# A change to a kernel

A Trainium2 kernel in raw Bass. Each change is traced through the code before it is run; then its result is given, and at the end why.

## The inputs

From the reference program:

~~~python
D_MODEL = 1024
BATCH = 1
SEQ = 2048
DEPTH = 1
HEAD_DIM = 64
ATTN_GROUPS = ((128, 1), (512, 4), (2048, 16))
N_ATTN_GROUPS = len(ATTN_GROUPS)
HEADS_PER_GROUP = 8
N_ATTN_HEADS = N_ATTN_GROUPS * HEADS_PER_GROUP
ATTN_OUT_WIDTH = HEADS_PER_GROUP * HEAD_DIM
QKV_WIDTH = 3 * N_ATTN_HEADS * HEAD_DIM
BLOCK = 128
REL_BUCKETS = 32
REL_MAX_DIST = 2048
SSM_WIDTH = D_MODEL // 2
SSM_GROUP = 16
SSM_GROUPS = SSM_WIDTH // SSM_GROUP
SSM_STATE = 64
IN_WIDTH = QKV_WIDTH + SSM_WIDTH + 2 * D_MODEL
N_EXPERTS = 32
TOP_K = 4
D_FF = D_MODEL
SWIGLU_LIMIT = 7.0
SWIGLU_ALPHA = 1.702
EPS = 1e-6
kernel_name = "hybrid_dilated_attn_s5_moe_block"
~~~

The reference program's inputs, by name, type and shape:

~~~text
x: float32 [1, 2048, 1024]
g_mix: float32 [1, 1024]
w_in: float32 [1, 1024, 7168]
q_gain: float32 [1, 3, 64]
k_gain: float32 [1, 3, 64]
rel_bias: float32 [32, 24]
ssm_a_re: float32 [1, 32, 64]
ssm_a_im: float32 [1, 32, 64]
ssm_log_dt: float32 [1, 32]
ssm_b_re: float32 [1, 32, 64, 16]
ssm_b_im: float32 [1, 32, 64, 16]
ssm_c_re: float32 [1, 32, 16, 64]
ssm_c_im: float32 [1, 32, 16, 64]
ssm_d: float32 [1, 512]
w_glu: float32 [1, 512, 512]
b_glu: float32 [1, 512]
w_attn_proj: float32 [1, 512, 1024]
w_ssm_proj: float32 [1, 512, 1024]
w_out: float32 [1, 1024, 1024]
g_ffn: float32 [1, 1024]
w_router: float32 [1, 1024, 32]
b_router: float32 [1, 32]
w_gate_up: float32 [1, 32, 1024, 2048]
b_gate_up: float32 [1, 32, 2048]
w_down: float32 [1, 32, 1024, 1024]
b_down: float32 [1, 32, 1024]
~~~

## The kernel

This version passes the check below. Parts that the changes do not touch are left out, as marked.

~~~python
import math
from contextlib import ExitStack
import numpy as np
import concourse.bass as bass
from concourse import mybir
ALU = mybir.AluOpType
ACT = mybir.ActivationFunctionType
AX = mybir.AxisListType
F32 = mybir.dt.float32
F32R = mybir.dt.float32r
I32 = mybir.dt.int32
U32 = mybir.dt.uint32
ds = bass.ds
P = 128
D = 1024
KD = D // P
S = 2048
NT = S // P
DH = 64
GROUPS = ((128, 1), (512, 4), (2048, 16))
HG = 8
AW = HG * DH
NFT = AW // P
# ... lines 24 to 30 left out
STEPS_W = 384
RW = DH + 2
SW = 512
SG, SC, SN = 32, 16, 64
PAIRS = SG // 2
# ... lines 36 to 52 left out
class Tools:
# ... lines 54 to 57 left out
    def sb(self, name, shape, dt=F32):
        return self.ctx.enter_context(self.nc.sbuf_tensor(f"{self.tag}_{name}", list(shape), dt))
# ... lines 60 to 77 left out
    def sems(self, names):
        return [self.sem(n) for n in names.split()]
class Steps:
    def __init__(self, eng, sem, base=0):
        self.eng, self.sem, self.base, self.n = eng, sem, base, 0
# ... lines 83 to 91 left out
def make_constants(nc, ident, upper, ones):
    with ExitStack() as ctx:
        t_ = Tools(nc, ctx, "cst")
        filled, made = t_.sems("filled made")
# ... lines 96 to 107 left out
def project(nc, x, g_row, w_in, ident, ssm, rel_bias, onehot, prm, rho, s5_d, rows_d, rep_d, u_d, qkv_d, gate_d,
# ... lines 109 to 119 left out
    BP = 4
# ... lines 121 to 187 left out
]
# ... lines 189 to 213 left out
    with ExitStack() as ctx:
        t_ = Tools(nc, ctx, "prj")
# ... lines 216 to 237 left out
        u_lead, map_lead = t_.sems("u_lead map_lead")
        (g_in, ss_ready, ms_ready, rms_ready, rstd_ready, h_ready, turned, high_ready, low_ready, wh_ready, wl_ready,
         w_free, mm, act_done, dve_done, gated, q_done, summed, sq_ready, hss_ready, hrms_ready,
         hrstd_ready, eps_ready) = t_.sems(
            "g_in ss_ready ms_ready rms_ready rstd_ready h_ready turned high_ready low_ready wh_ready wl_ready "
            "w_free mm act_done dve_done gated q_done summed sq_ready hss_ready hrms_ready hrstd_ready eps_ready")
        (sum_in, sum_step, sum_ready, sum_out, comb_ready, comb_out, a12_out, blk_step, blk_sum, blk_high,
         blk_ready) = t_.sems("sum_in sum_step sum_ready sum_out comb_ready comb_out a12_out blk_step blk_sum blk_high blk_ready")
        tab_out = [t_.sem(f"tab_out{z}") for z in range(2)]
        zeroed, pads_out = t_.sems("zeroed pads_out")
        (prm_in, dt_ready, step, decay_known, rho_ready, tab_ready, hot_in, negated, rows_mm, rows_saved,
         rows_out, rep_out) = t_.sems("prm_in dt_ready step decay_known rho_ready tab_ready hot_in negated rows_mm rows_saved "
                             "rows_out rep_out")
        cpad_out = [t_.sem(f"cpad_out{z}") for z in range(2)]
        (c_in, step_p, blocks_ready, cpad_ready, inm_ready, in_turned, first_mm, inT_saved, first_saved, inT_out,
         first_out, step_f) = t_.sems("c_in step_p blocks_ready cpad_ready inm_ready in_turned first_mm inT_saved first_saved inT_out "
# ... lines 254 to 268 left out
        rows = [t[0:HG, at:at + STEPS_W] for t, at in ((xt[2], 0), (xt[2], 512), (gb, 0))]
# ... lines 270 to 297 left out
        with nc.Block(no_gpsimd_drain=True) as block:
            @block.gpsimd
            def _(pool):
# ... lines 301 to 303 left out
                def weight_sums(k):
# ... lines 305 to 307 left out
                    pool.tensor_tensor(b12, b22, b12, ALU.subtract).then_inc(sum_ready, 1)
                    go_sum(pool.tensor_tensor(b22, b22, b11, ALU.subtract))
                    pool.tensor_tensor(b21, b21, b22, ALU.subtract).then_inc(sum_ready, 1)
                def row_sums(n):
# ... lines 312 to 315 left out
                    pool.tensor_tensor(z[:, hi], xl[:, lo], xu[:, lo], ALU.subtract).then_inc(comb_ready, 1)
                    pool.wait_ge(comb_ready, 4 * n + 2)
                    pool.tensor_tensor(xu[:, lo], z[:, lo], xl[:, lo], ALU.subtract).then_inc(comb_ready, 1)
                    pool.wait_ge(comb_ready, 4 * n + 3)
                    pool.wait_ge(a12_out, 16 * n + 16)
                    pool.tensor_tensor(xl[:, hi], xl[:, hi], xu[:, lo], ALU.subtract).then_inc(comb_ready, 1)
# ... lines 322 to 364 left out
            def _(sp):
# ... lines 366 to 456 left out
                def store_rows():
                    sp.wait_ge(rows_saved, NG)
                    for g in range(NG):
                        sp.dma_start(rows_d[g * HG:(g + 1) * HG, :], rows[g]).then_inc(rows_out, 16)
# ... lines 461 to 619 left out
            def _(act):
# ... lines 621 to 633 left out
                def high(i):
# ... lines 635 to 638 left out
                    act.activation(ah[o][:, :, j * P:(j + 1) * P], pt[i % 2][:, :].rearrange("p (k n) -> p k n", k=KH),
                                   ACT.Copy).then_inc(high_ready, 1)
                def split(s):
# ... lines 642 to 648 left out
                    act.activation(wh[:, s % RING, :], raw[s % RAW], ACT.Copy).then_inc(wh_ready, 1)
                def sum_high(n):
                    o, kks = SUMMED[n // 2][0], slice(n % 2 * 2, n % 2 * 2 + 2)
                    act.wait_ge(blk_sum, n + 1)
                    act.activation(ah[o][:, kks, :], place(xt[n % 2], 0, KH // 2, CH), ACT.Copy).then_inc(blk_high, 1)
                def leave(g):
# ... lines 655 to 657 left out
                    if g in out_of:
# ... lines 659 to 661 left out
                        act.activation(ot[e % OR][:, :], bank(g)[:, :],
                                       ACT.Sigmoid if outs[e][1] == GATE else ACT.Copy).then_inc(act_done, 1)
                    else:
                        if before_u[g]:
                            act.wait_ge(dve_done, before_u[g])
                        act.activation(u_of(g)[:, :], bank(g)[:, :], ACT.Copy).then_inc(act_done, 1)
# ... lines 668 to 705 left out
                def head_roots(g):
                    if g in out_of and out_of[g] in q_no:
# ... lines 708 to 711 left out
                        act.activation(hrms[:, i % 2, :], hss[:, i % 2, :], ACT.Sqrt, bias=eps[:, :],
                                       scale=1.0 / DH).then_inc(hrms_ready, 1)
# ... lines 714 to 726 left out
                for g in range(NSTEP + 4):
# ... lines 728 to 756 left out
                    if g == MAPS + 6:
                        act.wait_ge(decay_known, 1)
                        act.activation(rho[:, :], lre, ACT.Exp, scale=float(TS)).then_inc(rho_ready, 1)
            @block.vector
            def _(dve):
# ... lines 762 to 780 left out
                def low(i):
# ... lines 782 to 784 left out
                    tt(al[o][part], pt[i % 2][:, :].rearrange("p (k n) -> p k n", k=KH), ah[o][part].bitcast(F32),
                       ALU.subtract).then_inc(low_ready, 1)
                def split(s):
                    dve.wait_ge(wh_ready, s + 1)
                    tt(wl[:, s % RING, :], raw[s % RAW], wh[:, s % RING, :].bitcast(F32), ALU.subtract).then_inc(
# ... lines 790 to 816 left out
                def sum_op(n):
# ... lines 818 to 833 left out
                    else:
                        dve.wait_ge(blk_high, 2 * (n // 8) + part + 1)
                        tt(al[o][:, kks, :], whole, hi(o), ALU.subtract).then_inc(blk_ready, 1)
# ... lines 837 to 969 left out
                def bias_rows():
                    for g in range(NG):
                        dve.wait_ge(rows_mm, g + 1)
                        dve.tensor_copy(rows[g], pt[g % 2][0:HG, 0:STEPS_W]).then_inc(rows_saved, 1)
                def blocks(p):
                    for h in range(2):
                        rows, cols = slice(SN * h, SN * (h + 1)), slice(SC * h, SC * (h + 1))
                        dve.tensor_copy(bblk[p % 2][rows, 0, cols], br[rows, p, :]).then_inc(blocks_ready, 1)
                        tsc(bblk[p % 2][rows, 1, cols], bi[rows, p, :], -1.0, None, ALU.mult).then_inc(blocks_ready, 1)
# ... lines 979 to 1052 left out
def s5(nc, u_d, ident, rho, s5_d, y_out, loads, early, rows0):
    tab_d, cpad_d, inT_d, first_d = s5_d
    BP = 4
    NB = PAIRS // BP
# ... lines 1057 to 1059 left out
    with ExitStack() as ctx:
        t_ = Tools(nc, ctx, "s5")
# ... lines 1062 to 1081 left out
        next_in, half_ordered = t_.sems("next_in half_ordered")
        tok_in = [None] + [t_.sem(f"tok_in{f}") for f in range(1, NB)]
        tab_in, map_in, cpad_in, f_in, y_stored = ([t_.sem(f"{n}{z}") for z in range(2)] for n in (
            "tab_in", "map_in", "cpad_in", "f_in", "y_stored"))
        (ordered, zeroed, u_turned, u8_ready, x_mm, x_saved, step_v, rotated, scanned, st_ready, y_mm, y_saved, o_turned,
         o_saved) = t_.sems(
            "ordered zeroed u_turned u8_ready x_mm x_saved step_v rotated scanned st_ready y_mm y_saved o_turned "
            "o_saved")
        with nc.Block(no_gpsimd_drain=True) as block:
            @block.sync
            def _(sp):
# ... lines 1093 to 1112 left out
                def load_outputs(b):
                    q = slice(b * BP, (b + 1) * BP)
# ... lines 1115 to 1122 left out
                def store(b):
                    sp.wait_ge(o_saved, 4 * (b + 1))
# ... lines 1125 to 1132 left out
                for b in range(2, NB):
                    load_maps(b)
                for b in range(2, NB):
# ... lines 1136 to 1141 left out
                for b in range(NB):
                    store(b)
                sp.wait_ge(next_in, 16 * len(loads))
                for z in range(2):
                    sp.wait_ge(y_stored[z], 16 * NB // 2)
            @block.gpsimd
            def _(pool):
# ... lines 1149 to 1162 left out
                for b in range(1, NB):
                    order(b)
            @block.tensor
            def _(pe):
# ... lines 1167 to 1179 left out
                def chunk_states(p):
# ... lines 1181 to 1191 left out
                    for r in range(2):
                        for h in range(2):
                            rows = slice(SN * h, SN * (h + 1))
                            for k in range(KT):
                                last = pe.matmul(ps_x[q // 2][rows, q % 2, r, :], inT[b % 2][q][:, k, r, rows],
# ... lines 1197 to 1227 left out
                def turn_outputs(b):
                    pe.wait_ge(y_saved, BP * b + BP)
                    for n in range(4):
                        i = 4 * b + n
                        if i >= 2:
                            pe.wait_ge(o_saved, i - 1)
# ... lines 1234 to 1238 left out
                for b in range(NB):
# ... lines 1240 to 1242 left out
                    if b + 2 < NB:
                        forward(b + 2)
                turn_outputs(NB - 1)
            @block.scalar
            def _(act):
                def save_inputs(p):
# ... lines 1249 to 1252 left out
                    act.activation(u8[b % 2][:, q, :, :, :].rearrange("p h k n -> p (h k) n"), ps_t[:, :, :],
                                   ACT.Copy).then_inc(u8_ready, 1)
                def save_states(b, n):
# ... lines 1256 to 1258 left out
                    act.activation(xs[:, 2 * n:2 * n + 2, :, :], ps_x[n][:, :, :, :], ACT.Copy).then_inc(x_saved, 1)
# ... lines 1260 to 1273 left out
                for b in range(NB):
                    save_outputs(b)
                    if b + 2 < NB:
                        forward(b + 2)
            @block.vector
            def _(dve):
                tt, stt = dve.tensor_tensor, dve.scalar_tensor_tensor
                go = Steps(dve, step_v)
                def scan(b):
                    z = b % 2
                    ct, sn = tab[z][:, 0, :, :], tab[z][:, 1, :, :]
                    q = slice(b * BP, (b + 1) * BP)
# ... lines 1286 to 1297 left out
                    go(tt(z_in[:, 1, :, :], rt[2], rt[3], ALU.subtract))
# ... lines 1299 to 1307 left out
                    for h in range(2):
                        rows = slice(SN * h, SN * (h + 1))
                        tt(st[z][rows, h, 0, :, 1:], rt[0][rows, :, 0:n], rt[1][rows, :, 0:n], ALU.subtract)
                        last = stt(st[z][rows, h, 1, :, 1:], rt[2][rows, :, 0:n], -1.0, rt[3][rows, :, 0:n], ALU.mult,
                                   ALU.subtract)
# ... lines 1313 to 1316 left out
                def save_yT(b):
                    if b >= 2:
                        dve.wait_ge(y_stored[b % 2], 16 * (b // 2))
                    for n in range(4):
                        i = 4 * b + n
                        dve.wait_ge(o_turned, i + 1)
                        dve.tensor_copy(yT[b % 2][:, :].rearrange("p (n j) -> p j n", j=TS)[:, 4 * n:4 * n + 4, :],
                                        ps_o[i % 2][:, :, :]).then_inc(o_saved, 1)
                for b in range(2):
                    scan(b)
                for b in range(NB):
                    if b + 2 < NB:
                        scan(b + 2)
                    save_yT(b)
def bucket_onehot():
    hot = np.zeros((BUCKETS + 1, len(GROUPS), STEPS_W), np.float32)
    exact = BUCKETS // 2
    for g, (window, dilation) in enumerate(GROUPS):
        steps = 2 * P - 1 - np.arange(STEPS_W)
        inside = (steps >= 0) & (steps <= window // dilation)
        dist = np.clip(steps, 0, None) * dilation
        far = exact + (np.log(np.maximum(dist, 1).astype(np.float32) / exact) / np.log(MAX_DIST / exact)
                       * (BUCKETS - exact)).astype(np.int32)
        bucket = np.where(dist < exact, dist, np.minimum(far, BUCKETS - 1))
        hot[bucket[inside], g, np.nonzero(inside)[0]] = 1.0
        hot[BUCKETS, g] = np.where(inside, 0.0, MASKED)
    return hot
def shifted_bias(rep_d, g):
# ... lines 1345 to 1351 stand in the diff
    blocks += [(2, r, 16, True) for r in range(16)]
    NBL = len(blocks)
    PB = HG // 2
    NU = NBL * PB
    with ExitStack() as ctx:
        t_ = Tools(nc, ctx, "att")
        bias = [early[:, :].rearrange("p (h s) -> p h s", h=HG)]
# ... lines 1359 to 1367 stand in the diff
        raw = [t_.sb(f"raw{r}", [P, 2 * AW]) for r in range(PR)]
        sb = [t_.ps(f"s{z}", (P, 2, 2 * P)) for z in range(3)]
        tb = [t_.ps(f"t{z}", (P, 2, 2 * P)) for z in range(2)]
        ob = [t_.ps(f"o{z}") for z in range(2)]
        qk = t_.ps("qk", (P, NFT, P))
        blk_in = [t_.sem(f"blk_in{r}") for r in range(NB)]
# ... lines 1374 to 1387 stand in the diff
                def load(n):
                    g, row, step, _ = blocks[n]
                    if n >= NB:
                        sp.wait_ge(pv_mm, PB * (n - NB + 2))
                    sp.dma_start(blk[n % NB][:, :, :], qkv_d[g, row:row + (P - 1) * step + 1:step, :, :]).then_inc(
                        blk_in[n % NB], 16)
                def load_bias(g):
                    sp.dma_start(bias[g][:, :, :], shifted_bias(rep_d, g)).then_inc(bias_in[g], 16)
                for n in range(1, NB - 1):
                    load(n)
                for g in range(1, len(GROUPS)):
                    load_bias(g)
                for n in range(NBL):
                    if n + NB - 1 < NBL:
                        load(n + NB - 1)
                    if n % 2 == 0 and n // 2 < len(pieces):
                        r = n // 2
                        if r >= PR:
                            sp.wait_ge(low, r - PR + 1)
                        sp.dma_start(raw[r % PR][:, :], pieces[r][0]).then_inc(raw_in[r % PR], 16)
                    if n == NT + 1:
                        sp.wait_ge(s_read, 2 * PB * NT)
                        sp.dma_start(early[:, :].rearrange("p (k n) -> p k n", n=CH), y_src).then_inc(y0_in, 16)
                    g, row, step, _ = blocks[n]
                    sp.wait_ge(o_saved, n + 1)
                    sp.dma_start(att_d[g, row:row + (P - 1) * step + 1:step, :],
                                 ao[n % AO][:, :, :].rearrange("p h w -> p (h w)")).then_inc(ao_out[n % AO], 16)
                sp.wait_ge(y0_in, 16)
                for z in range(AO):
# ... lines 1417 to 1431 stand in the diff
                        pool.wait_ge(raw_in[r % PR], 16 * (r // PR) + 16)
# ... lines 1433 to 1444 stand in the diff
                def turn_k(n):
                    pe.wait_ge(q_ready, 2 * n + 2)
                    for f in range(NFT):
                        last = pe.transpose(qk[:, f, :], blk[n % NB][:, 1, f * P:(f + 1) * P], ident[:, :])
                    last.then_inc(k_turned, 1)
                def scores(u):
# ... lines 1451 to 1464 stand in the diff
                    pe.wait_ge(p_ready, 2 * u + 2)
                    if u >= 2:
                        pe.wait_ge(pt_ready, u - 1)
                    for e in range(2):
                        for k in range(first(n) // P, 2):
                            last = pe.transpose(tb[u % 2][:, e, k * P:(k + 1) * P], pp[u % 3][:, e, k * P:(k + 1) * P],
                                                ident[:, :])
                    last.then_inc(t_mm, 1)
                def values(u):
                    n, j = divmod(u, PB)
                    k0 = first(n) // P
                    pe.wait_ge(pt_ready, u + 1)
                    if j == 0 and n >= 2:
                        pe.wait_ge(o_saved, n - 1)
                    for e in range(2):
                        cols = slice((2 * j + e) * DH, (2 * j + e + 1) * DH)
                        for k in range(k0, 2):
                            last = pe.matmul(ob[n % 2][:, cols], ppT[u % 3][:, e, k * P:(k + 1) * P],
                                             blk[(n - 1 + k) % NB][:, 2, cols], start=(k == k0), stop=(k == 1))
                    last.then_inc(pv_mm, 1)
                turn_q(0)
                turn_k(0)
                for step in range(NU + 3):
                    n, j = divmod(step, PB)
                    if step < NU:
                        scores(step)
                    if n + 1 < NBL:
                        if j == 0:
                            turn_q(n + 1)
                        elif j == 2:
                            turn_k(n + 1)
                    if 0 <= step - 2 < NU:
                        turn_p(step - 2)
                    if 0 <= step - 3:
# ... lines 1499 to 1510 stand in the diff
                    for e in range(2):
                        h = 2 * j + e
                        act.wait_ge(s_read, 2 * u + e + 1)
                        if e == 0 and u >= 3:
                            act.wait_ge(t_mm, u - 2)
                        act.activation(pp[u % 3][:, e, off:], sc[u % 3][:, e, off:], ACT.Exp, bias=ao[n % AO][:, h, DH:DH + 1],
                                       scale=-1.0, accum_out=ao[n % AO][:, h, DH + 1:DH + 2]).then_inc(p_ready, 1)
                def save_o(n):
                    act.wait_ge(pv_mm, PB * (n + 1))
# ... lines 1520 to 1530 stand in the diff
            @block.vector
            def _(dve):
# ... lines 1533 to 1543 stand in the diff
                    if j == 0 and n and blocks[n][0] != blocks[n - 1][0]:
                        dve.wait_ge(bias_in[blocks[n][0]], 16)
                    if j == 0 and n >= AO:
                        dve.wait_ge(ao_out[n % AO], 16 * (n // AO))
                    dve.wait_ge(s_mm, u + 1)
                    if u >= 3:
                        dve.wait_ge(p_ready, 2 * (u - 3) + 2)
                    for e in range(2):
                        h = 2 * j + e
                        dve.tensor_tensor_reduce(sc[u % 3][:, e, off:], sb[u % 3][:, e, off:],
                                                 bias[blocks[n][0]][:, h, off:], 1.0, MASKED, ALU.add, ALU.min,
                                                 ao[n % AO][:, h, DH:DH + 1]).then_inc(s_read, 1)
                def save_p(u):
                    off = first(u // PB)
                    dve.wait_ge(t_mm, u + 1)
# ... lines 1559 to 1573 stand in the diff
    NG = len(GROUPS)
    COMBINE_AT, TURN_AT, SPLIT_AT = ((2, 3, 4, 5), (0, 1, 3, 4)), ((3, 4, 5, 6), (1, 3, 4, 5)), (1, 0)
    GLU_AT = {2: (0, 1), 4: (2, 3)}
    GATED_AT, LOAD_AT = (3, 5), ((2, 3, 4, 5), (1, 2, 4, 5))
    GR, MR, OB = 3, 3, 4
    with ExitStack() as ctx:
        t_ = Tools(nc, ctx, "mix")
        ring = [t_.sb(f"ring{r}", [P, 2, CH]) for r in range(GR)]
        gh, gl, wsh, wsl, wah, wal = weights
        a_at, c_at, m_at = KA * CH, KA * CH + 2 * NG * HG * RW, KA * CH + 2 * NG * HG * RW + 2 * AW
        y = early[:, :].rearrange("p (k n) -> p k n", k=KA)
        yh, yl, ah, al = ([t_.sb(f"{n}{z}", [P, KA, CH], F32R) for z in range(2)] for n in ("yh", "yl", "ah", "al"))
        sg = [spare[:, z * CH:(z + 1) * CH] for z in range(2)]
        mx = [rows0[:, r * CH:(r + 1) * CH] for r in range(MR)]
        tb = [t_.sb(f"tb{z}", [P, CH]) for z in range(2)]
        bg = t_.sb("bg", [P, KA])
        a = [[spare[:, a_at + n * HG * RW:a_at + (n + 1) * HG * RW].rearrange("p (h w) -> p h w", h=HG)
              for n in range(z * NG, (z + 1) * NG)] for z in range(2)]
        low, den, rden = ([spare[:, at + z * HG:at + (z + 1) * HG] for z in range(2)]
                          for at in (2 * CH + 2 * HG * n for n in range(3)))
        dif, wgt, part = ([spare[:, at + z * NG * HG:at + (z + 1) * NG * HG].rearrange("p (g h) -> p g h", g=NG)
                           for z in range(2)] for at in (2 * CH + 6 * HG + 2 * NG * HG * n for n in range(3)))
        comb, (m1, m2) = ([spare[:, at + n * AW:at + (n + 1) * AW] for n in range(2)] for at in (c_at, m_at))
        pg = [t_.ps(f"g{z}") for z in range(2)]
        pt = [t_.ps(f"t{z}", (P, NFT, P)) for z in range(2)]
# ... lines 1599 to 1602 left out
        (bg_in, y_in, yh_ready, yl_ready, glu_mm, sig, gated, y2h_ready, y2l_ready, step, added,
         dif_ready, w_ready, combined, turned, ah_ready, al_ready, mm, weighed_a, weighed_b, mx_ready, wo_in) = t_.sems(
            "bg_in y_in yh_ready yl_ready glu_mm sig gated y2h_ready y2l_ready step added "
            "dif_ready w_ready combined turned ah_ready al_ready mm weighed_a weighed_b mx_ready wo_in")
        with nc.Block(no_gpsimd_drain=True) as block:
            @block.sync
            def _(sp):
# ... lines 1610 to 1639 left out
                for c in range(NCH):
                    for o in range(NO):
# ... lines 1642 to 1649 left out
                        if c == NCH - 1 and o < 4:
# ... lines 1651 to 1653 left out
                            sp.dma_start(spare[:, 2 * o * D:2 * (o + 1) * D],
# ... lines 1655 to 1666 left out
            def _(pe):
                def turn(n):
# ... lines 1669 to 1671 left out
                    for f in range(NFT):
                        last = pe.transpose(pt[n % 2][:, f, :], comb[n % 2][:, f * P:(f + 1) * P], ident[:, :])
                    last.then_inc(turned, 1)
                def glu(c, parts):
                    z = c % 2
                    for f in parts:
                        if KA * c + f >= 2:
                            pe.wait_ge(sig, KA * c + f - 1)
                        for k in range(KA):
                            if f == 0:
                                pe.wait_ge(yl_ready, KA * c + k + 1)
                            for w, x in ((gh, yh), (gh, yl), (gl, yh)):
                                last = pe.matmul(pg[f % 2][:, :], w[:, k, f * P:(f + 1) * P], x[z][:, k, :],
                                                 start=(k == 0 and w is gh and x is yh), stop=(k == KA - 1 and w is gl))
                        last.then_inc(glu_mm, 1)
                def product(c, o, j):
# ... lines 1688 to 1694 left out
                    for k in range(KA):
                        if o == 0 and j == 0:
                            pe.wait_ge(y2l_ready, KA * c + k + 1)
                        for w, x in ((wh, xh), (wh, xl), (wl, xh)):
                            last = pe.matmul(po[b][:, :], w[:, k, o * P:(o + 1) * P], x[z][:, k, :],
                                             start=(k == 0 and w is wh and x is xh), stop=(k == KA - 1 and w is wl))
# ... lines 1701 to 1719 left out
            def _(act):
                def split_y(c):
# ... lines 1722 to 1725 left out
                    for k in range(KA):
                        act.activation(yh[c % 2][:, k, :], y[:, k, :], ACT.Copy).then_inc(yh_ready, 1)
# ... lines 1728 to 1732 left out
                def split_gated(c):
                    act.wait_ge(glu_mm, KA * c + KA)
                    for k in range(KA):
                        act.wait_ge(gated, KA * c + k + 1)
                        act.activation(yh[c % 2][:, k, :], y[:, k, :], ACT.Copy).then_inc(y2h_ready, 1)
# ... lines 1738 to 1742 left out
                def save(n):
                    act.wait_ge(turned, n + 1)
                    act.activation(ah[n // NBLK % 2][:, :, n % NBLK * P:(n % NBLK + 1) * P], pt[n % 2][:, :, :],
                                   ACT.Copy).then_inc(ah_ready, 1)
# ... lines 1747 to 1790 left out
            def _(dve):
                tt = dve.tensor_tensor
                def split_y(c):
                    for k in range(KA):
                        dve.wait_ge(yh_ready, KA * c + k + 1)
                        tt(yl[c % 2][:, k, :], y[:, k, :], yh[c % 2][:, k, :].bitcast(F32), ALU.subtract).then_inc(yl_ready, 1)
# ... lines 1797 to 1799 left out
                def split_gated(c):
                    for k in range(KA):
                        dve.wait_ge(y2h_ready, KA * c + k + 1)
                        tt(yl[c % 2][:, k, :], y[:, k, :], yh[c % 2][:, k, :].bitcast(F32), ALU.subtract).then_inc(
                            y2l_ready, 1)
                chain = Steps(dve, step)
                def compare(n):
                    z = n % 2
                    dve.wait_ge(a_in[z], 16 * NG * (n // 2) + 16 * NG)
                    m = [x[:, :, DH] for x in a[z]]
                    chain(tt(low[z][:, :], m[0], m[1], ALU.min))
                    chain(tt(low[z][:, :], low[z][:, :], m[2], ALU.min))
                    for g in range(NG):
                        last = tt(dif[z][:, g, :], low[z][:, :], m[g], ALU.subtract)
                    last.then_inc(dif_ready, 1)
                def combine(n):
                    z = n % 2
                    dve.wait_ge(w_ready, n + 1)
                    for g in range(NG):
                        last = tt(part[z][:, g, :], wgt[z][:, g, :], a[z][g][:, :, DH + 1], ALU.mult)
# ... lines 1820 to 1836 left out
                def save(n):
# ... lines 1838 to 1840 left out
                    tt(al[z][part_], pt[n % 2][:, :, :], ah[z][part_].bitcast(F32), ALU.subtract).then_inc(al_ready, 1)
# ... lines 1842 to 1900 left out
def route(nc, x, mixed_d, w, early, g_row, w_router, b_router, ident, upper, ones, acc_d, h2_d, slots_d,
          table_d):
    with ExitStack() as ctx:
        t_ = Tools(nc, ctx, "rt")
# ... lines 1905 to 1913 left out
        ss, ms, rms, rstd, top, nbest, esum, resum, tok = (t_.sb(n, [P, 1]) for n in (
            "ss", "ms", "rms", "rstd", "top", "nbest", "esum", "resum", "tok"))
# ... lines 1916 to 1926 left out
        both, upto, before, above = (t_.sb(n, [P, NK, NE]) for n in ("both", "upto", "before", "above"))
        row, ei, nth, kind, own, later, whole, at, pair = (t_.sb(n, [P, 1]) for n in (
# ... lines 1929 to 1939 left out
        (wh_ready, wl_ready, mh_ready, ml_ready, c_in, iot, mm, x1_ready, step, ms_ready, rms_ready, h2_ready, turned, h2T_ready, lg_mm, ex_in,
         ex_ready, mask_ready, rank_mm, rank_read, pay_ready, pay_free, sc_out, cnt_mm, fin, tab_out) = t_.sems(
            "wh_ready wl_ready mh_ready ml_ready c_in iot mm x1_ready step ms_ready rms_ready h2_ready turned h2T_ready lg_mm ex_in "
            "ex_ready mask_ready rank_mm rank_read pay_ready pay_free sc_out cnt_mm fin tab_out")
        rows = lambda ap, t: ap[ds(t * P, P), :]
        with nc.Block(no_gpsimd_drain=True) as block:
            @block.sync
            def _(sp):
                def load(t, z):
                    sp.dma_start(mt[z][:, :].rearrange("p (k n) -> p k n", k=KD),
                                 mixed_d[:, :, ds(t * P, P)]).then_inc(x_in[z], 16)
                    sp.dma_start(xt[z][:, :], rows(x, t)).then_inc(x_in[z], 16)
# ... lines 1952 to 1961 left out
            def _(act):
# ... lines 1963 to 1966 left out
                def normalise(t, z):
                    act.wait_ge(ms_ready, t + 1)
                    act.activation(rms[:, :], ms[:, :], ACT.Sqrt).then_inc(rms_ready, 1)
                    act.dma_start(rows(acc_d, t), x1[z][:, :]).then_inc(x1_out[z], 16)
                    act.wait_ge(h2_ready, t + 3)
                    act.dma_start(rows(h2_d, t), h2[z][:, :]).then_inc(h2_out[z], 16)
                def save(t):
                    for h in range(2):
# ... lines 1975 to 1977 left out
                        act.activation(h2T[:, 4 * h:4 * h + 4, :], pt[h][:, :].rearrange("p (k n) -> p k n", k=4),
                                       ACT.Copy).then_inc(h2T_ready, 1)
# ... lines 1980 to 1983 left out
                def split(t, i, z, first=False):
# ... lines 1985 to 1988 left out
                    act.activation(mh[z][:, :], mt[z][:, :], ACT.Copy).then_inc(mh_ready, 1)
# ... lines 1990 to 1996 left out
                for k in range(KD):
                    act.activation(wh[:, k, :], w[:, k, :], ACT.Copy).then_inc(wh_ready, 1)
# ... lines 1999 to 2100 left out
            def _(dve):
# ... lines 2102 to 2124 left out
                def split(t, z):
                    dve.wait_ge(mh_ready, t + 1)
                    tt(ml[z][:, :], mt[z][:, :], mh[z][:, :].bitcast(F32), ALU.subtract).then_inc(ml_ready, 1)
# ... lines 2128 to 2162 left out
                for k in range(KD):
                    dve.wait_ge(wh_ready, k + 1)
                    tt(wl[:, k, :], w[:, k, :], wh[:, k, :], ALU.subtract).then_inc(wl_ready, 1)
# ... lines 2166 to 2230 left out
def experts(nc, ident, w_gu, b_gu, w_down, b_down, h2_d, acc_d, slots_d, table_d):
# ... lines 2232 to 2234 left out
    with ExitStack() as ctx:
        t_ = Tools(nc, ctx, "ex")
# ... lines 2237 to 2254 left out
        own = t_.sb("own", [P, 1])
# ... lines 2256 to 2260 left out
        (tab_in, sl0_in, b_in, bd_in, wgh_ready, wgl_ready, wdh_ready, wdl_ready, gu_mm, down_mm, gu_read, act_ready, gate_read, sig,
         part_ready, lower, prod, at_step, turned, xh_ready, xl_ready, sl_in, g_in, cur_ready, b_ready, y_ready, y_scaled, y_out,
         y_free, pos_ready, lim_in, inside_ready, rows_in, rows_high, rows_split, own_ready, chosen_ready) = t_.sems(
# ... lines 2264 to 2289 left out
        with nc.Block() as block:
# ... lines 2291 to 2337 left out
            def _(pool):
# ... lines 2339 to 2364 left out
                def tile(i, size):
# ... lines 2366 to 2376 left out
                    pool.tensor_copy(own[:, :], lim[:, 0:1]).then_inc(own_ready, 1)
                    stop_until(pool, own_ready, i + 1, tick)
                    pool.tensor_scalar(chosen[:, :], lane[:, :], own[:, :], None, ALU.is_equal).then_inc(chosen_ready, 1)
# ... lines 2380 to 2499 left out
            def _(act):
                act.wait_ge(rows_in, 32)
                act.activation(biases_[0:2 * NE, :], bd[0:2 * NE, :], ACT.Copy).then_inc(rows_high, 1)
                ends = numbers(act)
                def split_gate_up(i, f, free=None):
# ... lines 2505 to 2507 left out
                    act.activation(flat(wgh[f % 2][:, :, :, :]), flat(wg[f % RAW][:, :, :, :]), ACT.Copy).then_inc(
                        wgh_ready, 1)
                def split_down(i, f, free=None):
# ... lines 2511 to 2513 left out
                    act.activation(wdh[f % 2][:, :], wd[f % RAW][:, :], ACT.Copy).then_inc(wdh_ready, 1)
                def save_x(i, nb, size=LARGE):
                    for b in range(nb):
                        g, h = divmod(b, 2)
                        act.wait_ge(turned, B6 * i + b + 1)
                        act.activation(xh[:, 4 * h:4 * h + 4, g * P:(g + 1) * P],
                                       turn_bank(b, size)[:, :].rearrange("p (k n) -> p k n", k=4),
                                       ACT.Copy).then_inc(xh_ready, counts_for(b, nb))
                def scale(done, g, ng):
                    act.wait_ge(cur_ready, done + 1)
                    act.wait_ge(y_ready, done * B6 + (2 * g + 2 if g < ng - 1 else B6))
                    act.activation(y[:, g, :], y[:, g, :], ACT.Copy, scale=cur[:, g, 1:2].bitcast(F32)).then_inc(
                        y_scaled, 1 if g < ng - 1 else 1 + G3 - ng)
                def weigh(i, size):
# ... lines 2528 to 2530 left out
                    for b in range(4):
                        g, h = divmod(b, 2)
                        m = P // 2 if stacked(g, size) else P
                        last = act.activation(y[0:m, g, h * 512:(h + 1) * 512], down[b][0:m, :], ACT.Copy,
                                              scale=cur[0:m, g, 1:2].bitcast(F32))
# ... lines 2536 to 2580 left out
            def _(dve):
# ... lines 2582 to 2584 left out
                tt(biases_[NE:2 * NE, :], bd[NE:2 * NE, :], biases_[NE:2 * NE, :].bitcast(F32),
                   ALU.subtract).then_inc(rows_split, 1)
# ... lines 2587 to 2589 left out
                def split_gate_up(s, z, r):
                    dve.wait_ge(wgh_ready, s + 1)
                    tt(flat(wgl[z][:, :, :, :]), flat(wg[r][:, :, :, :]), flat(wgh[z][:, :, :, :]).bitcast(F32),
                       ALU.subtract).then_inc(wgl_ready, 1)
                def split_down(s, z, r):
                    dve.wait_ge(wdh_ready, s + 1)
                    tt(wdl[z][:, :], wd[r][:, :], wdh[z][:, :].bitcast(F32), ALU.subtract).then_inc(wdl_ready, 1)
# ... lines 2597 to 2600 left out
                def save_x(i, nb, size=LARGE):
                    for b in range(nb):
# ... lines 2603 to 2605 left out
                        tt(xl[part], turn_bank(b, size)[:, :].rearrange("p (k n) -> p k n", k=4), xh[part].bitcast(F32),
                           ALU.subtract).then_inc(xl_ready, counts_for(b, nb))
                def tile(i, size):
# ... lines 2609 to 2616 left out
                    for f in range(NF):
# ... lines 2618 to 2639 left out
                        if stacked(nb // 2 - 1, size):
                            for a, b, t, c in ((0, tail, atl, 0), (tail, size, ath, P // 2)):
                                tt(t[z][:, a + c:b + c], at[z][:, a:b], ath[z][:, a:b].bitcast(F32),
                                   ALU.subtract).then_inc(act_ready, 1)
                        else:
                            tt(atl[z][:, w], at[z][:, w], ath[z][:, w].bitcast(F32), ALU.subtract).then_inc(act_ready, 2)
# ... lines 2646 to 2689 left out
def hybrid_layer(nc, a, acc_d):
# ... lines 2691 to 2707 left out
    with ExitStack() as outer:
# ... lines 2709 to 2711 left out
        with ExitStack() as over:
# ... lines 2713 to 2721 left out
            gains = [pt.sb(f"gain{n}", [P, len(GROUPS)]) for n in "qk"]
# ... lines 2723 to 2727 left out
            spare = Tools(nc, over, "wo").sb("spare", [P, KD * D])
            with ExitStack() as ctx:
# ... lines 2730 to 2733 left out
                pieces = [(a["w_glu"][:, k:k + 2, :].rearrange("p k n -> p (k n)"),
# ... lines 2735 to 2786 left out
~~~

## The check

Each version is built for the chip and then run in the instruction-level simulator with its race detector on. The run must end, and the outputs must be finite and agree with the reference within bounds. A version can fail by a data race, a semaphore race, a deadlock, NaN or inf, wrong values, a read of memory that it has not written, or a refusal by the build. The simulator fills memory that was never written with NaN and refuses most reads of bytes that still belong to an earlier tile.

## Change 1, to the kernel above

~~~diff
--- before.py
+++ after.py
@@ -1345,7 +1345,7 @@
     return bass.AP(rep_d.tensor, rep_d.offset + g * HG * STEPS_W + P - 1,
                    [[len(GROUPS) * HG * STEPS_W - 1, P], [STEPS_W, HG], [1, 2 * P]])
 def attention(nc, qkv_d, gains, rep_d, ident, pieces, spare, early, rows0, y_src, att_d):
-    NB, PR = 6, 3
+    NB, PR, KR = 6, 1, 3
     AO = 4
     blocks = [(0, b * P, 1, b == 0) for b in range(NT)]
     blocks += [(1, b * 4 * P + r, 4, b == 0) for r in range(4) for b in range(NT // 4)]
@@ -1359,9 +1359,11 @@
         bias += [t_.sb(f"bias{g}", [P, HG, 2 * P]) for g in range(1, len(GROUPS))]
         blk = [rows0[:, :].rearrange("p (i n) -> p i n", i=3)]
         blk += [spare[:, r * 3 * AW:(r + 1) * 3 * AW].rearrange("p (i n) -> p i n", i=3) for r in range(NB - 1)]
-        qz = [t_.sb(f"qz{z}", [P, HG, P]) for z in range(2)]
-        kT = [t_.sb(f"kT{z}", [P, NFT, 2 * P]) for z in range(2)]
-        sc = [t_.sb(f"sc{z}", [P, 2, 2 * P]) for z in range(3)]
+        qT = [t_.sb(f"qT{z}", [P, HG, P], F32R) for z in range(2)]
+        qh, ql = ([t[:, i * NFT:(i + 1) * NFT, :] for t in qT] for i in range(2))
+        kh, kl = ([t_.sb(f"{n}{r}", [P, NFT, 2, P], F32R) for r in range(KR)] for n in ("kh", "kl"))
+        sc = [t_.sb(f"sc{z}", [P, 2, 2 * P]) for z in range(2)]
+        sc += [spare[:, (NB - 1) * 3 * AW:].rearrange("p (e n) -> p e n", e=2)]
         pp = [t_.sb(f"pp{z}", [P, 2, 2 * P]) for z in range(3)]
         ppT = [t_.sb(f"ppT{z}", [P, 2, 2 * P]) for z in range(3)]
         ao = [t_.sb(f"ao{z}", [P, HG, RW]) for z in range(AO)]
@@ -1374,14 +1376,11 @@
         ao_out = [t_.sem(f"ao_out{z}") for z in range(AO)]
         raw_in = [t_.sem(f"raw_in{r}") for r in range(PR)]
         bias_in = [t_.sem(f"bias_in{g}") for g in range(len(GROUPS))]
-        (y0_in, gain_ready, high, low, zeros, q_turned, q_ready, k_turned, k_ready, k_kept, s_mm, s_read, p_ready, t_mm, pt_ready, pv_mm,
-         o_saved) = t_.sems("y0_in gain_ready high low zeros q_turned q_ready k_turned k_ready k_kept s_mm s_read p_ready t_mm "
+        (y0_in, gain_ready, high, low, zeros, q_turned, q_high, q_ready, k_turned, k_high, k_ready, s_mm, s_read, p_ready, t_mm, pt_ready, pv_mm,
+         o_saved) = t_.sems("y0_in gain_ready high low zeros q_turned q_high q_ready k_turned k_high k_ready s_mm s_read p_ready t_mm "
                             "pt_ready pv_mm o_saved")
         def first(n):
             return P if blocks[n][3] else 0
-        def goes_on(n):
-            return n < NBL and not blocks[n][3]
-        kept = [sum(goes_on(m + 1) for m in range(n)) for n in range(NBL + 1)]
         with nc.Block(no_gpsimd_drain=True) as block:
             @block.sync
             def _(sp):
@@ -1417,15 +1416,11 @@
                     sp.wait_ge(ao_out[z], 16 * len(range(z, NBL, AO)))
             @block.gpsimd
             def _(pool):
-                for z in range(2):
-                    pool.memset(qz[z][:, :, :], 0.0).then_inc(zeros, 1)
+                for r in range(KR):
+                    for t in (kh[r], kl[r]):
+                        pool.memset(t[:, :, :, :].bitcast(F32), 0.0).then_inc(zeros, 1)
                 t_.clear_used(pool)
                 for n in range(NBL):
-                    if goes_on(n + 1):
-                        pool.wait_ge(k_ready, n + 1)
-                        if n:
-                            pool.wait_ge(s_mm, PB * n)
-                        pool.tensor_copy(kT[(n + 1) % 2][:, :, 0:P], kT[n % 2][:, :, P:2 * P]).then_inc(k_kept, 1)
                     if n % 2 and n // 2 < len(pieces):
                         r = n // 2
                         _, h, l = pieces[r]
@@ -1433,12 +1428,13 @@
                         pool.tensor_copy(h, raw[r % PR][:, :]).then_inc(high, 1)
                         pool.wait_ge(high, r + 1)
                         pool.tensor_tensor(l, raw[r % PR][:, :], h.bitcast(F32), ALU.subtract).then_inc(low, 1)
+                pool.wait_ge(low, len(pieces))
             @block.tensor
             def _(pe):
                 def turn_q(n):
                     if n:
                         pe.wait_ge(blk_in[n % NB], 16 * (n // NB) + (16 if n % NB else 0))
-                        pe.wait_ge(k_ready, n)
+                        pe.wait_ge(k_ready, 2 * n)
                     for f in range(NFT):
                         last = pe.transpose(qk[:, f, :], blk[n % NB][:, 0, f * P:(f + 1) * P], ident[:, :])
                     last.then_inc(q_turned, 1)
@@ -1451,14 +1447,14 @@
                     n, j = divmod(u, PB)
                     off = first(n)
                     if j == 0:
-                        pe.wait_ge(k_ready, n + 1)
-                        if not off:
-                            pe.wait_ge(k_kept, kept[n])
+                        pe.wait_ge(k_ready, 2 * n + 2)
                     if u >= 3:
                         pe.wait_ge(s_read, 2 * (u - 3) + 2)
-                    for e in range(2):
-                        last = pe.matmul(sb[u % 3][:, e, off:], qz[n % 2][:, 2 * j + e, :], kT[n % 2][:, j, off:],
-                                         start=True, stop=True)
+                    for k in range(off // P, 2):
+                        own = (n - 1 + k) % KR
+                        for q, t in ((qh, kh), (qh, kl), (ql, kh)):
+                            last = pe.matmul(sb[u % 3][:, :, k * P:(k + 1) * P], q[n % 2][:, j, :], t[own][:, j, :, :],
+                                             start=(q is qh and t is kh), stop=(q is ql))
                     last.then_inc(s_mm, 1)
                 def turn_p(u):
                     n = u // PB
@@ -1499,12 +1495,19 @@
                         values(step - 3)
             @block.scalar
             def _(act):
-                act.wait_ge(zeros, 2)
+                act.wait_ge(gain_ready, 1)
                 def save_q(n):
                     act.wait_ge(q_turned, n + 1)
+                    act.activation(qh[n % 2], qk[:, :, :], ACT.Copy).then_inc(q_high, 1)
+                def save_k(n):
+                    g = blocks[n][0]
+                    act.wait_ge(k_turned, n + 1)
+                    if n < KR:
+                        act.wait_ge(zeros, 2 * n + 2)
                     for e in range(2):
                         rows = slice(DH * e, DH * e + DH)
-                        act.activation(qz[n % 2][rows, e:HG:2, :], qk[rows, :, :], ACT.Copy).then_inc(q_ready, 1)
+                        act.activation(kh[n % KR][rows, :, e, :], qk[rows, :, :], ACT.Copy,
+                                       scale=gains[1][rows, g:g + 1]).then_inc(k_high, 1)
                 def probabilities(u):
                     n, j = divmod(u, PB)
                     off = first(n)
@@ -1520,11 +1523,14 @@
                     act.activation(ao[n % AO][:, :, 0:DH], ob[n % 2][:, :].rearrange("p (h d) -> p h d", h=HG),
                                    ACT.Copy).then_inc(o_saved, 1)
                 save_q(0)
+                save_k(0)
                 for u in range(NU):
                     n, j = divmod(u, PB)
-                    probabilities(u)
                     if j == 0 and n + 1 < NBL:
                         save_q(n + 1)
+                    if j == 2 and n + 1 < NBL:
+                        save_k(n + 1)
+                    probabilities(u)
                     if j == 3 and n:
                         save_o(n - 1)
                 save_o(NBL - 1)
@@ -1533,11 +1539,17 @@
                 dve.scalar_tensor_tensor(gains[1][:, :], gains[0][:, :], -(DH ** -0.5), gains[1][:, :], ALU.mult,
                                          ALU.mult).then_inc(gain_ready, 1)
                 dve.wait_ge(gain_ready, 1)
-                def save_k(n):
+                def low_q(n):
+                    dve.wait_ge(q_high, n + 1)
+                    dve.tensor_tensor(ql[n % 2], qk[:, :, :], qh[n % 2].bitcast(F32), ALU.subtract).then_inc(q_ready, 2)
+                def low_k(n):
                     g = blocks[n][0]
-                    dve.wait_ge(k_turned, n + 1)
-                    dve.tensor_scalar(kT[n % 2][:, :, P:2 * P], qk[:, :, :], gains[1][:, g:g + 1], None,
-                                      ALU.mult).then_inc(k_ready, 1)
+                    for e in range(2):
+                        rows = slice(DH * e, DH * e + DH)
+                        dve.wait_ge(k_high, 2 * n + e + 1)
+                        dve.scalar_tensor_tensor(kl[n % KR][rows, :, e, :], qk[rows, :, :], gains[1][rows, g:g + 1],
+                                                 kh[n % KR][rows, :, e, :].bitcast(F32), ALU.mult,
+                                                 ALU.subtract).then_inc(k_ready, 1)
                 def add_bias(u):
                     n, j = divmod(u, PB)
                     off = first(n)
@@ -1559,15 +1571,18 @@
                     if u >= 3:
                         dve.wait_ge(pv_mm, u - 2)
                     dve.tensor_copy(ppT[u % 3][:, :, off:], tb[u % 2][:, :, off:]).then_inc(pt_ready, 1)
-                save_k(0)
+                low_q(0)
+                low_k(0)
                 for step in range(NU + 2):
                     n, j = divmod(step, PB)
                     if step < NU:
                         add_bias(step)
-                    if j == 2 and n + 1 < NBL:
-                        save_k(n + 1)
                     if step >= 2:
                         save_p(step - 2)
+                    if j == 0 and n + 1 < NBL:
+                        low_q(n + 1)
+                    if j == 2 and n + 1 < NBL:
+                        low_k(n + 1)
 def mix(nc, ident, yT_d, att_d, gate_d, weights, b_glu, w_out, spare, early, rows0, x_rows, mixed_d):
     KA = AW // P
     NO = D // P
~~~

### Trace

1. The diff in order.
- `NB, PR, KR = 6, 1, 3`: `raw` shrinks to one slot; a K ring of three is named.
- Tiles: `qz`, `kT` go; `qT` (halves `qh`, `ql`), `kh`, `kl` come in F32R; `sc[2]` moves into the tail of `spare`.
- Semaphores: `k_kept` goes, `q_high` and `k_high` come; `goes_on` and `kept` go.
- Pool: six memsets on `zeros`; the K carry with its `k_ready` and `s_mm` waits goes; a final wait on `low`.
- PE: `turn_q` waits `2 * n`; `scores` becomes three products per half.
- ACT: `save_q` reduced, `save_k` added, both placed before `probabilities`.
- DVE: `low_q` and `low_k` replace `save_k`, after `save_p`.

2. `raw` with one slot. SP sends piece r at n = 2r after `low` >= r - PR + 1 = r. Piece 1 (n = 2) waits for 1, which is Pool's subtract of piece 0, the last reader of the slot. `raw_in[0]` is awaited at 16r+16, and DMA r is issued only after DMA r-1 was consumed, so two DMAs never share the count in flight. Pool now needs nothing else, and piece r-1 was sent two trips earlier, so no cycle. The final `pool.wait_ge(low, len(pieces))` covers the last subtract.

3. `sc[2]`. `spare` is [P, 8192]; five blocks of 1536 take 0 to 7679; the tail is 512 = 2 x 256, the shape needed. `add_bias` writes it at u = 2 before `probabilities(2)` reads it, and reuse waits `p_ready` 2(u-3)+2. First blocks write and read only `off:`. In the printed attention lines nothing else touches the tail.

4. Space. Removed: `qz` 8192, `kT` 8192, one `sc` 2048, two `raw` 8192. Added: `qT` 8192, six K tiles 24576. Net +6144. New attention tiles per partition: bias 16384, `qT` 8192, K 24576, `sc` 4096, `pp` and `ppT` 12288, `ao` 4 x 2112 = 8448, `raw` 4096: 78080. With `spare` 32768, `early` 8192, `rows0` 6144, and six weight tiles of 8192 x 2 + 16384 x 4 = 81920, the sum is 207104. Against about 208 KiB that leaves about 5,700 for `ident`, gains and the like. The mix phase, holding the same arguments, needs at least ring 12288 + eight 8192 tiles + `tb` 4096 = 81920, above 78080. The enclosing lines are left out, but the sum fits. PSUM stays 3 + 2 + 2 + 1 = 8 banks.

5. Zeros. Each K tile is zeroed whole, then only rows of half e in column group e are overwritten, so the off-diagonal halves stay zero. `save_k(n)` for n < 3 waits `zeros` 2, 4, 6: the memsets go kh[0], kl[0], kh[1], and so on, so the count covers exactly the pair. Could DVE write `kl` before its memset? It waits `k_high`, which follows ACT's `zeros` wait. PE comes after `k_ready`. Each Pool core works in order, so a count of 2n+2 means that the first 2n+2 memsets are complete.

6. Bank `qk`. `turn_q(n)` -> ACT copy -> `q_high` n+1 -> DVE subtract -> `q_ready` 2n+2 -> `turn_k(n)`. Then ACT reads rows 0–63, increments `k_high` to 2n+1, and reads rows 64–127 while DVE reads rows 0–63. Is that a bank conflict? The Trainium skill's PSUM page states that different quadrants of one bank run clean; ACT has quadrants 2 and 3, DVE 0 and 1. DVE's second half waits 2n+2, after both ACT reads. `turn_q(n+1)` waits `k_ready` 2n+2, both DVE halves. No overlap remains.

7. Operands. `scalar_tensor_tensor` takes one PSUM tensor, one SBUF tensor and a pointer scalar, all starting on partition 0 or 64; a single PSUM input is allowed. ACT's scale is a [64, 1] pointer, and `gains[1]` is final because ACT waits `gain_ready` 1. The memset goes through an F32 view of an F32R tile; the page about the F32R rules does not settle it, and the Trainium skill does not say it is forbidden. The bytes are zeros, exact in any rounding. Matmul operands are both F32R: stationary [128,128], moving [128,2,128], output 256 columns.

8. Scores. Rows 0–63 of `qh[:, j]` are head 2j, rows 64–127 head 2j+1; the zeros select them, so output e is head 2j+e. For k = 0, `start` is on qh·kh, then qh·kl adds, ql·kh ends. For k = 1 `start` clears the whole bank's bits: does that spoil k = 0? The skill's PSUM page says that bits, not data, are cleared, and the k = 0 group is already finished. `own` is (n-1)%3 and n%3; at n = 1 slots 0, 1; at n = 17 slots 1, 2; a first block runs only k = 1. `q is qh` compares list objects, four distinct lists. The dropped ql·kl term is tiny; k·gain minus kh goes to kl, with the sign kept.

9. Reuse. `save_k(n+1)` overwrites slot (n-2)%3, last read by block n-1's scores. It waits `k_turned` n+2, from transposes issued after scores(4n+2); the skill's TensorE page says that matmuls complete in program order, so those reads are over. `save_q(n+1)` overwrites the copy of block n-1; `q_turned` n+2 follows scores(4n). `low_q` is behind `q_high`. PE saw `q_ready` 2n+2 in `turn_k(n)` before scores(4n), so `ql` is ready without a further wait.

10. Deadlock, first trips. ACT `save_q(0)`, DVE `low_q(0)`, PE `turn_k(0)`, ACT `save_k(0)`, DVE `low_k(0)`, `k_ready` 2, scores(0). PE then issues `turn_q(1)`; ACT `save_q(1)` precedes `probabilities(0)` and needs only that. DVE: add_bias(0), low_q(1). At step 2 PE runs scores(2), then turn_k(1), needing `q_ready` 4 from DVE step 0: free. DVE save_p(0) needs turn_p(0), issued after turn_k(1), needing prob(0): done. low_k(1) needs ACT `save_k(1)` at u = 2, needing `k_turned` 2 and prob(1) before it. scores(4) needs `k_ready` 4: reached.

11. Middle and end. At 4n+3 ACT `save_o(n-1)` waits `pv_mm` 4n, from values(4n-1) at PE step 4n+2, needing save_p(4n-1) at DVE step 4n+1. values(4n) needs save_p(4n), issued before low_k(n+1). Block n = 47 skips the turns on all three engines by `n + 1 < NBL`. Counts agree: `k_ready` 96, `q_ready` 96. The carry's removed waits guarded `kT`, which is gone.

12. Weighing. No fault followed from any step. The riskiest new access is ACT and DVE reading `qk` together in `save_k` and `low_k`, closed by `dve.wait_ge(k_high, 2 * n + e + 1)` and the disjoint quadrants. Remaining doubt lies in the F32 memset view and the unseen space. The forecast is that it passes.

Verdict before the run: it passes the check (chance of passing: 80 in 100).

### Result

The version passed the check. It also gave the right result on a Trainium2 chip.

## Why change 1 passed

A near version was refused by the build:

~~~text
AssertionError: ran out of SBUF while allocating tensor att_raw1 (dt.float32[128, 1024]); need 4096B, have 4064B (base=225280, top=229344)
  line 2798, in kernel: hybrid_layer(nc, a, out)
  line 2752, in hybrid_layer: attention(nc, qkv_d, gains, rep_d, ident, pieces, spare, early, rows0, yT_d[:, :, 0:CH], att_d)
  line 1370, in attention: raw = [t_.sb(f"raw{r}", [P, 2 * AW]) for r in range(PR)]
  line 59, in sb: return self.ctx.enter_context(self.nc.sbuf_tensor(f"{self.tag}_{name}", list(shape), dt))
~~~

From that version to this one:

~~~diff
--- before.py
+++ after.py
@@ -1346,5 +1346,5 @@
                    [[len(GROUPS) * HG * STEPS_W - 1, P], [STEPS_W, HG], [1, 2 * P]])
 def attention(nc, qkv_d, gains, rep_d, ident, pieces, spare, early, rows0, y_src, att_d):
-    NB, PR, KR = 6, 2, 3
+    NB, PR, KR = 6, 1, 3
     AO = 4
     blocks = [(0, b * P, 1, b == 0) for b in range(NT)]
@@ -1429,4 +1429,5 @@
                         pool.wait_ge(high, r + 1)
                         pool.tensor_tensor(l, raw[r % PR][:, :], h.bitcast(F32), ALU.subtract).then_inc(low, 1)
+                pool.wait_ge(low, len(pieces))
             @block.tensor
             def _(pe):
~~~

The tightest place is SBUF space. The change removes 26624 bytes per partition (`qz`, `kT`, one `sc`, two `raw`) and adds 32768 (`qT`, `kh`, `kl`): a net 6144. `NB, PR, KR = 6, 1, 3` keeps that within the limit.

The near version differs there by `PR` = 2. Its message says that `att_raw1` needs 4096B and has 4064B, from base=225280 to top=229344. It was 32 bytes short; with one slot the same allocation ends at 225280 with 4064 bytes free. The rule, that a tile must fit in what remains, comes from the message. The other differing line, `pool.wait_ge(low, len(pieces))`, cannot affect allocation; the version without it alone is not run.

One slot stays safe because SP waits `low` >= r - PR + 1 = r before sending piece r, so Pool's subtract of piece r-1 has finished.

The other close place is bank `qk`, which ACT and DVE read together. `dve.wait_ge(k_high, 2 * n + e + 1)` lets DVE start on rows 0-63 only after ACT has finished them, while ACT reads rows 64-127. By the Trainium skill's PSUM page, different quadrants of one bank run clean.

The trace in hindsight. The forecast was right. 

Step 4 decided it: the net +6144, the 78080 bytes of attention tiles and the 207104 total all recount. Its weight-tile figure of 81920 rested on left-out lines. The comparison with the mix phase needed no weight figure, since those arguments are common to both phases, but it assumed that the rest of the held memory is also common. The near version's message settles the space doubt: 4064 bytes remain after one `raw` slot.

Step 7's open doubt about the memset through `bitcast(F32)` is settled by the build accepting it and the chip run giving the right result. Steps 2, 6 and 9 close slot, bank and K-ring reuse with the correct waits.

To carry over. When a change adds SBUF tiles to a phase that is nearly full, add up the removed and added bytes per partition, and where a ring is shortened to pay for them, check that the wait for its slot still covers the last reader of the previous trip.
